# A change to a kernel

A Trainium2 kernel in Tile for eight cores. Each change is traced through the code before it is run; then its result is given, and at the end why.

## The inputs

From the reference program:

~~~python
D_MODEL = 1024
BATCH = 1
SEQ = 512
DEPTH = 1
CONV_CH = D_MODEL // 2
CONV_WIDTH = 31
N_HEADS = 8
HEAD_DIM = 64
ATTN_WIDTH = N_HEADS * HEAD_DIM
D_FF = ((8 * D_MODEL // 3 + 255) // 256) * 256
Q_BLOCK = 128
EPS = 1e-6
COL_SIZES = (2 * CONV_CH,
             ATTN_WIDTH,
             ATTN_WIDTH,
             ATTN_WIDTH,
             N_HEADS,
             D_MODEL,
             D_MODEL)
IN_COLS = sum(COL_SIZES)
COL_SPLITS = tuple(int(s) for s in np.cumsum(COL_SIZES)[:-1])
kernel_name = "hybrid_conformer_conv_fox_attention_swiglu"
_drawn_inputs = setup_float32
def setup_float32(seed: int = 0) -> dict:
    key = jax.random.key(0)
    ks = jax.random.split(key, 20)
    f32 = jnp.float32
    def nrm(k, shape, fan_in):
        return jax.random.normal(k, shape, f32) * fan_in ** -0.5
    def gain(k, shape):
        return 1.0 + 0.02 * jax.random.normal(k, shape, f32)
    return {
        "x": jax.random.normal(ks[0], (BATCH, SEQ, D_MODEL), f32),
        "g_mix": gain(ks[1], (DEPTH, D_MODEL)),
        "w_in": nrm(ks[2], (DEPTH, D_MODEL, IN_COLS), D_MODEL),
        "b_forget": jax.random.uniform(ks[3], (DEPTH, N_HEADS), f32, 2.0, 5.0),
        "w_dw": nrm(ks[4], (DEPTH, CONV_WIDTH, CONV_CH), CONV_WIDTH),
        "b_dw": 0.02 * jax.random.normal(ks[5], (DEPTH, CONV_CH), f32),
        "g_conv_ln": gain(ks[6], (DEPTH, CONV_CH)),
        "b_conv_ln": 0.02 * jax.random.normal(ks[7], (DEPTH, CONV_CH), f32),
        "w_conv_out": nrm(ks[8], (DEPTH, CONV_CH, D_MODEL), CONV_CH),
        "g_q": gain(ks[9], (DEPTH, HEAD_DIM)),
        "g_k": gain(ks[10], (DEPTH, HEAD_DIM)),
        "w_attn_out": nrm(ks[11], (DEPTH, ATTN_WIDTH, D_MODEL), ATTN_WIDTH),
        "w_out": nrm(ks[12], (DEPTH, D_MODEL, D_MODEL), D_MODEL),
        "g_ffn": gain(ks[13], (DEPTH, D_MODEL)),
        "w_ffn_in": nrm(ks[14], (DEPTH, D_MODEL, 2 * D_FF), D_MODEL),
        "w_ffn_out": nrm(ks[15], (DEPTH, D_FF, D_MODEL), D_FF),
    }
def setup_float32(seed=0):
    import zlib
    import numpy as np
    out = dict(_drawn_inputs(seed))
    spreads = {}
    factors = {'g_mix': 5.522,
     'b_dw': 10.492,
     'g_conv_ln': 20.209,
     'b_conv_ln': 48.698,
     'g_q': 8.0,
     'g_k': 8.0,
     'g_ffn': 10.351}
    for name, (base, spread) in spreads.items():
        noise = np.random.default_rng([zlib.crc32(name.encode()), seed]).standard_normal(out[name].shape)
        drawn = base * np.exp(spread * noise) if base else spread * noise
        out[name] = __import__('jax').numpy.asarray(drawn.astype(out[name].dtype))
    for name, factor in factors.items():
        out[name] = (out[name] * factor).astype(out[name].dtype)
    return out
def setup_inputs():
    return {k: jnp.asarray(v).astype(jnp.bfloat16) for k, v in setup_float32(0).items()}
~~~

## The kernel

This version passes the check below. Parts that the changes do not touch are left out, as marked.

~~~python
import concourse.bass as bass
from concourse import mybir
AF = mybir.ActivationFunctionType
ALU = mybir.AluOpType
AX = mybir.AxisListType
BF = mybir.dt.bfloat16
# ... lines 7 to 12 stand in the diff
        self.buf, self.shadow, self.steps = buf, shadow, steps
    def _then(self, f):
        return _View(self.buf, f(self.shadow), self.steps + [f])
    def __getitem__(self, k):
        return self._then(lambda a: a[k])
    def rearrange(self, *a, **k):
        return self._then(lambda t: t.rearrange(*a, **k))
    def unsqueeze(self, n):
        return self._then(lambda t: t.unsqueeze(n))
    def real(self):
        a = self.buf.bank
        for f in self.steps:
            a = f(a)
        return a
class _Buf:
    def __init__(self, name):
        self.name, self.bank, self.slot = name, None, None
        self.ops = []
def _box(ap):
    shape, pat = ap.shape, ap.ap
# ... lines 33 to 35 left out
        return (0, 1 << 30, 0, 1 << 30)
    ps = pat[0][0]
    p0, f0 = divmod(off, ps)
    f1 = f0 + sum(abs(s) * (n - 1) for s, n in pat[1:])
# ... lines 40 to 46 stand in the diff
        self.s = s
    def __enter__(self):
        self.s.group = self
# ... lines 50 to 56 stand in the diff
        self.acc = {}
        self.av = {}
        self.free = {}
        self.group = None
        self.bias = 0.0
    def ps(self, shape=(128, 512), dt=None):
        b = _Buf(f"ps{len(self.ops)}")
        n = 1
        for d in shape[1:]:
            n *= d
        def first(a):
            a = a[0:shape[0], 0:n]
            if len(shape) == 3:
                a = a.rearrange("p (a b) -> p a b", b=shape[2])
            elif len(shape) == 4:
                a = a.rearrange("p (a b c) -> p a b c", b=shape[2], c=shape[3])
            return a
        return _View(b, first(self.banks[0]), [first])
    def add(self, eng, cost, fn, outs, ins, xfer=0.0):
        if self.group is not None and self.group.eng == eng:
            op = self.group
            op.cost += cost
            op.fn.append(fn)
# ... lines 80 to 86 stand in the diff
                op.eng = eng
        for ap, w in [(a, True) for a in outs] + [(a, False) for a in ins]:
            if isinstance(ap, _View):
                key, box = ap.buf, None
                if ap.buf not in op.bufs:
                    op.bufs.append(ap.buf)
                if not ap.buf.ops or ap.buf.ops[-1] is not op:
                    ap.buf.ops.append(op)
            else:
                key, box = ap.tensor.name, _box(ap)
                if key not in self.acc:
                    op.wt = max(op.wt, self.av.get(key, 0.0))
                elif not w:
                    op.wt = max(op.wt, self.av.get(key, 0.0))
            lst = self.acc.setdefault(key, [])
# ... lines 102 to 112 stand in the diff
    def rec(self, name, eng, cost):
        sched = self
        class R:
            def __getattr__(self, meth):
                def call(*a, **k):
                    outs, ins = [], []
                    a = list(a)
                    if "out" in k:
                        outs.append(k["out"])
                        rest = a
                    else:
                        outs.append(a[0])
                        rest = a[1:]
                    if k.get("accum_out") is not None:
                        outs.append(k["accum_out"])
                    for v in list(rest) + [v for n, v in k.items() if n not in ("out", "accum_out")]:
                        if isinstance(v, _View) or (hasattr(v, "tensor") and hasattr(v, "ap")):
                            ins.append(v)
                    def fn():
                        r = lambda v: v.real() if isinstance(v, _View) else v
                        getattr(eng, meth)(*[r(v) for v in a], **{n: r(v) for n, v in k.items()})
# ... lines 134 to 202 stand in the diff
    n = 1
    for d in sh[1:]:
        n *= d
    return n
def _slow(aps):
    return any(isinstance(a, _View) or a.dtype == F32 for a in aps)
def _cost(eng):
    def pe(m, outs, ins, k):
        return max(_n(outs[0]), 24) * 0.00042 * (4 if _slow(ins[:1]) else 1) + 0.002
    def act(m, outs, ins, k):
        if m == "dma_start":
            return 0.1
        return 0.06 + 0.00083 * _n(outs[0]) + 0.093 * (len(outs) > 1 or len(ins) > 1)
    def dve(m, outs, ins, k):
        n = max([_n(outs[0])] + [_n(i) for i in ins])
        if _slow(outs + ins):
# ... lines 219 to 225 stand in the diff
        return 0.1
    return dict(PE=pe, ACT=act, DVE=dve, POOL=pool, SP=sp)[eng]
def input_shard_spec():
    return {
# ... lines 230 to 234 left out
def kernel(tc, ins, outs):
    nc = tc.nc
    PE, ACT, DVE, POOL, SP = nc.tensor, nc.scalar, nc.vector, nc.gpsimd, nc.sync
    from contextlib import ExitStack
    with ExitStack() as es:
        cst = es.enter_context(tc.sbuf_pool(name="cst", bufs=1))
        class wk:
            n = 0
            @staticmethod
            def tile(shape, dt, name):
                wk.n += 1
                return cst.tile(shape, dt, name=f"{name}_{wk.n}")
        pp = es.enter_context(tc.psum_pool(name="pp", bufs=1))
        es.enter_context(tc.manual_schedule())
        banks = [pp.tile([128, 512], F32, name=f"bank{i}") for i in range(8)]
        S = Sched(banks[:7])
        ps = S.ps
        x = ins["x"][0]
        xs = [cst.tile([128, 1024], BF, name=f"xs{i}") for i in range(4)]
        gm = cst.tile([128, 8], BF, name="gm")
# ... lines 255 to 262 stand in the diff
            v = win[:, :, base:base + step * n].rearrange("p k (j c) -> p k j c", c=step)
            return v[:, :, :, bass.ds(pid * width, width)]
        wqkv = cst.tile([128, 8, 192], BF, name="wqkv")
# ... lines 266 to 271 stand in the diff
        SP.dma_start(out=wgate[:].rearrange("p k (j c) -> p k j c", j=2), in_=cols(2568, 1024, 2, 128))
        wao = cst.tile([128, 8, 128], BF, name="wao")
        SP.dma_start(out=wao[0:64], in_=ins["w_attn_out"][0].rearrange("(r c) f -> c r f", c=64))
        wco = cst.tile([128, 8, 128], BF, name="wco")
        SP.dma_start(out=wco[0:64], in_=ins["w_conv_out"][0].rearrange("(r c) f -> c r f", c=64))
        wo = cst.tile([128, 1024], BF, name="wo")
        SP.dma_start(out=wo[:], in_=ins["w_out"][0])
        wfi = [cst.tile([128, 8, 352], BF, name=f"wfi{j}") for j in range(2)]
        w1 = ins["w_ffn_in"][0].rearrange("(k p) (j f) -> p k j f", p=128, j=2)
        wfo = cst.tile([128, 2, 1024], BF, name="wfo")
# ... lines 282 to 297 stand in the diff
        ppid = POOL.partition_id()
        POOL.affine_select(out=J[:], in_=J[:], pattern=[[1, 384]], base=-128, channel_multiplier=-1,
                           compare_op=ALU.not_equal, fill=1.0)
        ident = J[:, 128:256]
        bf_b = cst.tile([128, 1], BF, name="bf_b")
        gqk = cst.tile([128, 1], BF, name="gqk")
        gf8 = cst.tile([8, 128], BF, name="gf8")
        POOL.dma_start(out=bf_b[:], in_=ins["b_forget"][0:1, bass.ds(ppid, 1)].partition_broadcast(128))
        POOL.dma_start(out=gqk[0:64], in_=ins["g_q"][0].rearrange("(p o) -> p o", o=1))
        POOL.dma_start(out=gqk[64:128], in_=ins["g_k"][0].rearrange("(p o) -> p o", o=1))
        tri = cst.tile([128, 128], F32, name="tri")
        POOL.affine_select(out=tri[:], in_=ones[:], pattern=[[1, 128]], base=0, channel_multiplier=-1,
# ... lines 310 to 331 stand in the diff
        g32 = cst.tile([128, 32], F32, name="g32")
        gsum = cst.tile([128, 4, 32], F32, name="gsum")
# ... lines 334 to 345 stand in the diff
            POOL.tensor_copy(selr[:, 1], J[:, bass.ds(ppid * 32, 32)])
            DVE.tensor_reduce(s16[:], ident.rearrange("k (r m) -> k m r", r=8), axis=AX.X, op=ALU.add)
            DVE.memset(sel[:], 0.0)
            for b in range(2):
                DVE.tensor_scalar(sel[:, b, b::2], s16[:], 0.5, None, op0=ALU.mult)
            DVE.tensor_reduce(g32[:], ident.rearrange("k (r m) -> k m r", r=4), axis=AX.X, op=ALU.add)
            for q in range(4):
                DVE.tensor_copy(gsum[:, q], g32[:])
        ssx = cst.tile([128, 4], F32, name="ssx")
        rsx = cst.tile([128, 4], F32, name="rsx")
# ... lines 356 to 370 stand in the diff
            DVE.tensor_scalar(dg[:], ident, rsx[:, i:i + 1], None, op0=ALU.mult)
            for hf in range(2):
# ... lines 373 to 415 stand in the diff
            DVE.tensor_scalar(gq8[0:64], gqk[0:64], 0.125, None, op0=ALU.mult)
# ... lines 417 to 424 stand in the diff
                ACT.activation(junk[:, j], p[:, j * 64:(j + 1) * 64], AF.Square, scale=0.125,
                               accum_out=ss[:, j:j + 1])
            rstd(ss[:], ss[:])
# ... lines 428 to 438 stand in the diff
                i = 2 * h + b
                n = 128 * (i + 1)
                s = ps()
                PE.matmul(s[:, 0:n], qa[:, i * 128:(i + 1) * 128], ka[:, 0:n], start=True, stop=False)
                PE.matmul(s[:, n - 128:n], ident, mask[:], start=False, stop=True)
# ... lines 444 to 447 left out
                ACT.activation(P[:, 0:n], s[:, 0:n], AF.Exp, bias=nm[:, 0:1], accum_out=rsum[:])
                DVE.reciprocal(rsum[:], rsum[:])
                dg = wk.tile([128, 128], BF, name="dga")
                DVE.tensor_scalar(dg[:], ident, rsum[:, 0:1], None, op0=ALU.mult)
                t = ps()
# ... lines 453 to 464 stand in the diff
            for n, shp, dt in (("sa", [128, 8, 4], F32), ("oe", [128, 8, 128], BF), ("ce", [128, 8, 128], BF),
                               ("wor", [128, 2, 1024], BF), ("he", [128, 8, 256], BF), ("ffr", [128, 2, 1024], BF),
                               ("fa", [128, 8, 256], BF)):
                rx[f"{n}{h}"] = cst.tile(shp, dt, name=f"{n}{h}")
        cc = es.enter_context(tc.collective(replica_groups=GRP, shared_outs=[t[:] for t in rx.values()], sems=len(rx)))
        slots = dict(zip(rx, cc.sems))
        def xchg(name, in_ap, **pat):
            out_ap = rx[name][:]
            def fn():
# ... lines 474 to 476 left out
            S.add("POOL", 0.1, fn, [out_ap], [in_ap], xfer=byt / 360e3)
            return rx[name]
        def gather(name, src):
            return xchg(name, src, repeat="R p f -> S p R f")
        D = cst.tile([128, 16, 64], BF, name="D")
        cv = cst.tile([128, 3], F32, name="cv")
        def conv_consts():
            DVE.tensor_copy(cw[32:35, 64:128], cw[32:35, 0:64])
            p = ps((128, 35))
            PE.matmul(p[:], cw[:], J[0:35, 128:163], start=True, stop=True)
            w2c = cst.tile([128, 16], BF, name="w2c")
            DVE.tensor_scalar(w2c[:], p[:, 0:16], 0.5, None, op0=ALU.mult)
            DVE.tensor_scalar(cv[:, 1:3], p[:, 33:35], 0.5, None, op0=ALU.mult)
            DVE.tensor_tensor(D[:], w2c[:].unsqueeze(2).to_broadcast([128, 16, 64]),
# ... lines 491 to 498 stand in the diff
            DVE.scalar_tensor_tensor(a2[0:64, lo:lo + 256], tg[:], 1.0, p[0:64, :], op0=ALU.add, op1=ALU.mult)
            DVE.tensor_copy(a2[64:128, lo - 1:lo + 255], a2[0:64, lo:lo + 256])
        def conv(h):
            p = ps((128, 2, 64))
            for q in range(2):
                for j in range(16):
                    kk = 128 if j < 15 else 64
                    o = 2 * j + h * 256 + q * 128
                    PE.matmul(p[:, q], a2[0:kk, o:o + 128], D[0:kk, j], start=(j == 0), stop=False)
                PE.matmul(p[:, q], onesb[32:33, :], cw[32:33, 0:64], start=False, stop=True)
            st = cst.tile([128, 4], F32, name=f"st{h}")
            junk = wk.tile([128, 2, 64], BF, name="junkq")
            DVE.tensor_reduce(st[:, 0:2], p[:], axis=AX.X, op=ALU.add)
            for q in range(2):
                ACT.activation(junk[:, q], p[:, q], AF.Square, accum_out=st[:, 2 + q:3 + q])
            return p, gather(f"sa{h}", st[:])
        def conv_ln(h, p, sa):
            tot = wk.tile([128, 4], F32, name="tot")
            DVE.tensor_reduce(tot[:], sa[:].rearrange("p r f -> p f r"), axis=AX.X, op=ALU.add)
            mv = wk.tile([128, 3, 2], F32, name="mv")
            DVE.tensor_scalar(mv[:, 0], tot[:, 0:2], 1.0 / 512, None, op0=ALU.mult)
            DVE.tensor_tensor(mv[:, 2], mv[:, 0], mv[:, 0], op=ALU.mult)
            DVE.scalar_tensor_tensor(mv[:, 1], tot[:, 2:4], 1.0 / 512, mv[:, 2], op0=ALU.mult, op1=ALU.subtract)
            DVE.tensor_scalar(mv[:, 1], mv[:, 1], 0.0, EPS, op0=ALU.max, op1=ALU.add)
            POOL.tensor_tensor(mv[:, 1], mv[:, 1], mhalf[:, 0:2], op=ALU.pow)
            z = wk.tile([128, 2, 64], BF, name="z")
            for q in range(2):
                DVE.tensor_scalar(z[:, q], p[:, q], mv[:, 0, q:q + 1], mv[:, 1, q:q + 1], op0=ALU.subtract, op1=ALU.mult)
            zt = ps((128, 128))
            for q in range(2):
                PE.matmul(zt[q * 64:(q + 1) * 64, :], z[:, q], ident, start=True, stop=True)
            u = wk.tile([128, 128], F32, name="u")
            DVE.tensor_scalar(u[:], zt[:], cv[:, 1:2], cv[:, 2:3], op0=ALU.mult, op1=ALU.add)
            t = wk.tile([128, 128], F32, name="tu")
            ACT.activation(t[:], zt[:], AF.Tanh, scale=cv[:, 1:2], bias=cv[:, 2:3])
            cm = cst.tile([128, 128], BF, name=f"cm{h}")
            DVE.scalar_tensor_tensor(cm[:], t[:], 1.0, u[:], op0=ALU.add, op1=ALU.mult)
            return cm
        def gates(h):
# ... lines 538 to 546 stand in the diff
            mT = cst.tile([128, 256], BF, name=f"mT{h}")
            yp = [ps((128, 2, 128)), ps((128, 2, 128))]
            for w, ev, j in ((wco, ce, 0), (wao, oe, 1)):
                with S.bundle():
                    for r in range(8):
                        for b in range(2):
                            sl = slice(b * 64, (b + 1) * 64)
                            PE.matmul(yp[b][:, j], w[sl, r], ev[sl, r], start=(r == 0), stop=(r == 7))
            for b in range(2):
                bs = slice(b * 128, (b + 1) * 128)
                u = wk.tile([128, 2, 128], BF, name="um")
                DVE.scalar_tensor_tensor(u[:], tg[:, :, bs], 1.0, yp[b][:], op0=ALU.add, op1=ALU.mult)
# ... lines 559 to 561 left out
            return ap2d[:, b::2]
        def rs_out(h, tag, lhs_of, rhs_of, nk):
            part = cst.tile([128, 2, 1024], BF, name=f"{tag}p{h}")
# ... lines 565 to 577 stand in the diff
            terms = []
            if h is not None:
                terms += [(selr[:, b], xs[2 * h + b]) for b in range(2)]
            def go(lo, items, last):
                with S.bundle():
                    for n, (w, v) in enumerate(items):
                        for cq in range(4):
                            PE.matmul(acc[cq * 32:(cq + 1) * 32, :], w, v[:, cq * 256:(cq + 1) * 256],
                                      start=(lo + n == 0), stop=(last and n == len(items) - 1))
# ... lines 587 to 589 left out
            return acc
        gff = cst.tile([128, 8], F32, name="gff")
        def gff_load():
            p = ps((128, 8))
            PE.matmul(p[:], gf8[:], J[0:8, 128:136], start=True, stop=True)
            DVE.tensor_copy(gff[:], p[:])
        def norm2(h, rcv):
            acc = shard_sum(rcv, h)
            x2 = cst.tile([128, 256], F32, name=f"x2{h}")
            DVE.tensor_copy(x2[:], acc[:])
            junk = wk.tile([128, 256], BF, name="junk2")
# ... lines 601 to 607 stand in the diff
            DVE.tensor_scalar(v[:], g[:], 1.0 / 1024, EPS, op0=ALU.mult, op1=ALU.add)
            POOL.tensor_tensor(v[:], v[:], mhalf[:, 0:1], op=ALU.pow)
            dg = wk.tile([128, 128], BF, name="dg2")
            DVE.tensor_scalar(dg[:], ident, v[:, 0:1], None, op0=ALU.mult)
            t = ps((128, 2, 4, 32))
            for c2 in range(2):
                PE.matmul(t[:, c2], x2b[:, c2 * 128:(c2 + 1) * 128], dg[:], start=True, stop=True)
            hm = cst.tile([128, 8, 32], BF, name=f"hm{h}")
            DVE.tensor_tensor(hm[:].rearrange("p (q c) m -> p q c m", c=2), t[:].rearrange("p c q m -> p q c m"),
                              gff[:].rearrange("p (q c) -> p q c", c=2).unsqueeze(3).to_broadcast([128, 4, 2, 32]),
                              op=ALU.mult)
            he = gather(f"he{h}", hm[:].rearrange("p k m -> p (k m)"))
            return x2, he
        def ffn_in(h, he):
            hv = he[:].rearrange("p r (k m) -> p r k m", k=8)
            f = cst.tile([128, 3, 256], BF, name=f"f{h}")
            for m in range(3):
# ... lines 625 to 633 stand in the diff
                DVE.scalar_tensor_tensor(s[0:mm], t[0:mm], 1.0, p[0:mm, 0], op0=ALU.add, op1=ALU.mult)
                DVE.tensor_tensor(f[0:mm, m], s[0:mm], p[0:mm, 1], op=ALU.mult)
            return f
        def ffn_out(h, f):
            def lhs(k, b):
                return shard_cols(f[0:128 if k < 2 else 96, k], b)
            def rhs(k, ch):
                return (wfo[:, k] if k < 2 else wfo2[:])[:, ch * 512:(ch + 1) * 512]
            return rs_out(h, "ff", lhs, rhs, 3)
        def final(h, rcv, x2):
            acc = shard_sum(rcv)
            fin = cst.tile([128, 256], BF, name=f"fin{h}")
            DVE.tensor_tensor(fin[:], acc[:], x2[:], op=ALU.add)
            fa = gather(f"fa{h}", fin[:])
            for cq in range(4):
                dst = outs[0][0, h * 256:(h + 1) * 256, cq * 256:(cq + 1) * 256].rearrange("(r m) c -> m r c", m=32)
                (SP if cq % 2 else ACT).dma_start(out=dst, in_=fa[cq * 32:(cq + 1) * 32])
        def wout(h, mT):
            return rs_out(h, "wo", lambda k, b: shard_cols(mT[:], b), lambda k, ch: wo[:, ch * 512:(ch + 1) * 512], 1)
        wrm = cst.tile([128, 512], BF, name="wrm")
        nc.vector.memset(wrm[:], 0.0)
        def warm(n):
            for _ in range(n):
                nc.tensor.matmul(banks[7][:], wrm[:, 0:128], wrm[:], start=True, stop=True)
        def late_load(dst, src, after):
            DVE.tensor_copy(dst[0:1, 0:1] if len(dst.shape) == 2 else dst[0:1, 0, 0:1], after)
            S.add("SP", 0.1, lambda: nc.sync.dma_start(out=dst, in_=src), [dst], [], xfer=128 * _n(dst) * 2 / 360e3)
        S.bias = 10.0
# ... lines 662 to 664 left out
        rstd(rsx[:, 0:2], ssx[:, 0:2])
        rstd(rsx[:, 2:4], ssx[:, 2:4])
        DVE.tensor_copy(gmf[:], gm[:])
        qk_gains()
# ... lines 669 to 675 stand in the diff
        oe0 = gather("oe0", om0[:])
        conv_consts()
        glu(0)
# ... lines 679 to 681 left out
        for w in (wao, wco):
            DVE.tensor_copy(w[64:128], w[0:64])
        for j in range(2):
            for k in range(0, 8, 4):
                late_load(wfi[j][:, k:k + 4],
                          w1[:, k:k + 4, j, bass.ds(pid * 352, 352)], om0[0:1, 0:1])
        late_load(wfo[:], w2[0:256, :].rearrange("(m p) f -> p m f", p=128), cm0[0:1, 0:1])
        late_load(wfo2[:], w2[256:352, :], cm0[0:1, 0:1])
        tg0 = gates(0)
        mT0 = merge(0, tg0, oe0, ce0)
# ... lines 692 to 701 stand in the diff
        c1 = conv(1)
        cm1 = conv_ln(1, *c1)
        ce1 = gather("ce1", cm1[:])
        om1 = attn(1)
        oe1 = gather("oe1", om1[:])
        tg1 = gates(1)
# ... lines 708 to 713 stand in the diff
        warm(10)
        pe_t = 4.0
        for o in S.run():
            if o.eng == "PE":
                gap = o.start - pe_t
                if gap > 0.4:
                    warm(int(gap * 0.6 / 0.216))
# ... lines 721 to 723 stand in the diff
~~~

## The check

Each version is built for the chip and then run in the instruction-level simulator with its race detector on. The run must end, and the outputs must be finite and agree with the reference within bounds. A version can fail by a data race, a semaphore race, a deadlock, NaN or inf, wrong values, a read of memory that it has not written, or a refusal by the build. The simulator fills memory that was never written with NaN and refuses most reads of bytes that still belong to an earlier tile. Tile gives a tile its slot at its first write; tiles of one tag take their slots in the order in which the code first writes them, while other ready work may be reordered; a deadlock over slots is found when the kernel is built. The race detector takes semaphore waits and drains, with what follows from them, as order. Queue order serves between TensorE's matmuls and transposes, except in the row-tile case below; on another engine it does not order a compute instruction's write after an earlier compute instruction's read, whatever the distance. It also counts as data races, when nothing orders them, two engines on one PSUM bank and 32-partition quadrant, reads included; two matmuls from different row tiles of one tiling mode into one bank and quadrant; and two Pool instructions in which different Q7 cores both read or both write the same 16 partitions, the cores being counted from each operand's start partition. A wait on an engine's compute instruction covers its earlier compute instructions. Most reads of SBUF or PSUM bytes last written under another tensor's name are refused, padding included.

## Change 1, to the kernel above

~~~diff
--- before.py
+++ after.py
@@ -7,6 +7,7 @@
 F32 = mybir.dt.float32
 EPS = 1e-6
 ALL8 = ("core_a", "core_b", "hbm")
+DEBUG = True
 GRP = [list(range(8))]
 class _View:
     def __init__(self, buf, shadow, steps):
@@ -40,7 +41,7 @@
     return (p0, p0 + pat[0][1] - 1, f0, f1)
 class _Op:
     __slots__ = ("eng", "cost", "fn", "preds", "succs", "bufs", "prio", "left", "start", "end", "ready", "xfer", "idx",
-                 "bias", "wt")
+                 "bias", "wt", "alts")
 class _Bundle:
     eng = None
     def __init__(self, s):
@@ -50,7 +51,6 @@
     def __exit__(self, *a):
         self.s.group = None
 class Sched:
-    LAT = 0.2
     def __init__(self, banks):
         self.banks = banks
         self.ops = []
@@ -80,7 +80,7 @@
         else:
             op = _Op()
             op.eng, op.cost, op.fn, op.preds, op.succs, op.bufs = eng, cost, [fn], set(), set(), []
-            op.xfer, op.idx, op.bias, op.wt = xfer, len(self.ops), self.bias, 0.0
+            op.xfer, op.idx, op.bias, op.wt, op.alts = xfer, len(self.ops), self.bias, 0.0, None
             self.ops.append(op)
             if self.group is not None:
                 self.group = op
@@ -102,11 +102,16 @@
             for o, ob, ow in lst:
                 if o is op:
                     continue
-                if ow or w or (box is None and o.eng != eng):
+                if ow or w or (box is None and (o.eng != eng or o.alts or eng == "ANY")):
                     if box is None or (box[0] <= ob[1] and ob[0] <= box[1] and box[2] <= ob[3] and ob[2] <= box[3]):
                         op.preds.add(o)
                         o.succs.add(op)
             lst.append((op, box, w))
+        return op
+    def either(self, outs, ins, alts):
+        r = lambda v: v.real() if isinstance(v, _View) else v
+        op = self.add("ANY", min(c for c, _ in alts.values()), None, outs, ins)
+        op.alts = {e: (c, (lambda f=f: f(r))) for e, (c, f) in alts.items()}
         return op
     def bundle(self):
         return _Bundle(self)
@@ -134,69 +139,73 @@
                     return sched.add(name, cost(meth, outs, ins, k), fn, outs, ins)
                 return call
         return R()
+    def lat(self, a, b):
+        if a == b:
+            return dict(PE=0.0, DVE=0.07, ACT=0.06).get(a, 0.1)
+        return 0.27 if a == "PE" else (0.23 if b == "PE" else 0.15)
     def run(self):
         ops = self.ops
         for o in reversed(ops):
-            lat = o.xfer + self.LAT
-            o.prio = o.cost + max([lat + s.prio for s in o.succs], default=0.0)
+            o.prio = o.cost + max([o.xfer + (0.9 if o.xfer else 0) + 0.2 + s.prio for s in o.succs], default=0.0)
         for o in ops:
             o.prio += o.bias
-            o.left, o.ready = len(o.preds), o.wt
-        engs = sorted({o.eng for o in ops})
+            o.left = len(o.preds)
+        engs = ("PE", "ACT", "DVE", "POOL", "SP")
         free = {e: self.free.get(e, 0.0) for e in engs}
         ready = {e: [] for e in engs}
+        def arrive(o):
+            for e in (o.alts or {o.eng: 0}):
+                t = max([o.wt] + [p.end + (0.0 if p.xfer else self.lat(p.eng, e)) for p in o.preds])
+                ready[e].append((t, o))
         for o in ops:
             if not o.left:
-                ready[o.eng].append(o)
-        slot_t = [0.0] * len(self.banks)
-        slot_used = [None] * len(self.banks)
+                arrive(o)
+        nb = len(self.banks)
+        slot_t, slot_used = [0.0] * nb, [None] * nb
         dma = self.free.get("DMA", 0.0)
-        order = []
-        n = len(ops)
-        while len(order) < n:
+        done = 0
+        while done < len(ops):
             best = None
             for e in engs:
-                for o in ready[e]:
-                    t = max(free[e], o.ready)
+                for r, o in ready[e]:
+                    t = max(free[e], r)
                     need = [b for b in o.bufs if b.slot is None]
                     if need:
-                        av = sorted((slot_t[i], i) for i in range(len(self.banks)) if slot_used[i] is None)
+                        av = sorted(slot_t[i] for i in range(nb) if slot_used[i] is None)
                         if len(av) < len(need):
                             continue
-                        t = max(t, av[len(need) - 1][0])
-                    key = (round(t / 0.12), -o.prio, t, o.idx)
+                        t = max(t, av[len(need) - 1])
+                    fin = t + (o.alts[e][0] if o.alts else 0.0)
+                    key = (round(t / 0.1), -o.prio, fin, o.idx)
                     if best is None or key < best[0]:
-                        best = (key, o, t, need)
+                        best = (key, o, t, need, e)
             assert best is not None, "no PSUM bank for any ready op"
-            _, o, t, need = best
+            _, o, t, need, e = best
             for b in need:
-                av = sorted((slot_t[i], i) for i in range(len(self.banks)) if slot_used[i] is None)
-                b.slot = av[0][1]
+                b.slot = min((slot_t[i], i) for i in range(nb) if slot_used[i] is None)[1]
                 b.bank = self.banks[b.slot]
                 slot_used[b.slot] = b
-            o.start = t
-            o.end = t + o.cost
-            free[o.eng] = o.end
-            ready[o.eng].remove(o)
-            fin = o.end
+            if o.alts:
+                o.cost, fn = o.alts[e]
+                o.fn = [fn]
+            o.eng, o.start, o.end = e, t, t + o.cost
+            free[e] = o.end
+            for q in engs:
+                ready[q] = [x for x in ready[q] if x[1] is not o]
             if o.xfer:
-                dma = max(dma, o.end + 0.37) + o.xfer
-                fin = dma + 0.6
+                dma = max(dma, o.end + 0.4) + o.xfer
+                o.end = dma + (0.5 if e == "POOL" else 0.9)
+            o.left = None
+            done += 1
             for b in o.bufs:
-                if all(x.left is None or x is o for x in b.ops):
+                if all(x.left is None for x in b.ops):
                     slot_used[b.slot] = None
-                    slot_t[b.slot] = fin + self.LAT
-            o.left = None
-            order.append((o, dict(b=[(b, b.bank) for b in o.bufs])))
+                    slot_t[b.slot] = o.end + 0.2
             for s in o.succs:
                 s.left -= 1
-                lat = 0.06 if s.eng == o.eng else self.LAT
-                if s.eng == o.eng == "PE":
-                    lat = 0.0
-                s.ready = max(s.ready, fin + lat)
                 if s.left == 0:
-                    ready[s.eng].append(s)
-        self.order = sorted((o for o, _ in order), key=lambda o: (o.start, o.idx))
+                    arrive(s)
+        self.order = sorted(ops, key=lambda o: (o.start, o.idx))
         return self.order
 def _n(ap):
     sh = (ap.shadow if isinstance(ap, _View) else ap).shape
@@ -219,7 +228,7 @@
             return 0.065 + 0.00104 * n
         return 0.065 + n * (0.00026 if m in ("tensor_copy", "memset", "tensor_scalar") else 0.0006)
     def pool(m, outs, ins, k):
-        if k.get("op") == ALU.pow:
+        if ALU.pow in (k.get("op"), k.get("op1")):
             return 0.35 + 0.159 * _n(outs[0])
         return 0.12 + 0.001 * _n(outs[0])
     def sp(m, outs, ins, k):
@@ -255,8 +264,11 @@
         win = ins["w_in"][0].rearrange("(p k) f -> p k f", k=8)
         SP.dma_start(out=xs[0][:], in_=x[0:128, :])
         ACT.dma_start(out=xs[1][:], in_=x[128:256, :])
+        SP.dma_start(out=xs[2][:], in_=x[256:384, :])
         ACT.dma_start(out=gm[:], in_=ins["g_mix"][0].rearrange("(p k) -> p k", k=8))
-        ACT.dma_start(out=xs[2][:], in_=x[256:384, :])
+        tiny = cst.tile([128, 1], F32, name="tiny")
+        DVE.memset(tiny[:], 1.0)
+        ACT.activation(tiny[:], tiny[:], AF.Softplus)
         ACT.dma_start(out=xs[3][:], in_=x[384:512, :])
         pid = SP.partition_id()
         def cols(base, step, n, width):
@@ -266,6 +278,14 @@
         SP.dma_start(out=wqkv[:].rearrange("p k (j c) -> p k j c", j=3), in_=cols(1024, 512, 3, 64))
         wf = cst.tile([128, 8, 8], BF, name="wf")
         SP.dma_start(out=wf[:], in_=win[:, :, 2560:2568])
+        cw = cst.tile([35, 128], BF, name="cw")
+        DVE.memset(cw[:], 0.0)
+        wd = ins["w_dw"][0]
+        SP.dma_start(out=cw[0:15, :].rearrange("j (t c) -> j t c", t=2),
+                     in_=wd[0:30, bass.ds(pid * 64, 64)].rearrange("(j t) c -> j t c", t=2))
+        SP.dma_start(out=cw[15:16, 0:64], in_=wd[30:31, bass.ds(pid * 64, 64)])
+        for j, n in enumerate(("b_dw", "g_conv_ln", "b_conv_ln")):
+            SP.dma_start(out=cw[32 + j:33 + j, 0:64], in_=ins[n][0:1, bass.ds(pid * 64, 64)])
         wag = cst.tile([128, 8, 128], BF, name="wag")
         SP.dma_start(out=wag[:].rearrange("p k (j c) -> p k j c", j=2), in_=cols(0, 512, 2, 64))
         wgate = cst.tile([128, 8, 256], BF, name="wgate")
@@ -282,16 +302,12 @@
         wfo2 = cst.tile([96, 1024], BF, name="wfo2")
         w2 = ins["w_ffn_out"][0]
         J = cst.tile([128, 384], BF, name="J")
-        cw = cst.tile([35, 128], BF, name="cw")
         mhalf = cst.tile([128, 4], F32, name="mhalf")
-        epow = cst.tile([128, 4], F32, name="epow")
         onesb = cst.tile([64, 128], BF, name="onesb")
         mask = cst.tile([128, 128], BF, name="mask")
         ones = cst.tile([128, 128], F32, name="ones")
         DVE.memset(J[:], 0.0)
-        DVE.memset(cw[:], 0.0)
         DVE.memset(mhalf[:], -0.5)
-        DVE.memset(epow[:], 2.718281828459045)
         DVE.memset(onesb[:], 1.0)
         DVE.memset(mask[:], 0.0)
         DVE.memset(ones[:], 1.0)
@@ -310,22 +326,26 @@
                            compare_op=ALU.is_ge, fill=0.0)
         POOL.affine_select(out=mask[:], in_=mask[:], pattern=[[-1, 128]], base=0, channel_multiplier=1,
                            compare_op=ALU.is_ge, fill=-1e30)
-        wd = ins["w_dw"][0]
-        POOL.dma_start(out=cw[0:15, :].rearrange("j (t c) -> j t c", t=2),
-                       in_=wd[0:30, bass.ds(ppid * 64, 64)].rearrange("(j t) c -> j t c", t=2))
-        POOL.dma_start(out=cw[15:16, 0:64], in_=wd[30:31, bass.ds(ppid * 64, 64)])
-        def late_smalls():
-            for j, n in enumerate(("b_dw", "g_conv_ln", "b_conv_ln")):
-                nPOOL.dma_start(out=cw[32 + j:33 + j, 0:64], in_=ins[n][0:1, bass.ds(ppid * 64, 64)])
-            nPOOL.dma_start(out=gf8[:], in_=ins["g_ffn"][0].rearrange("(k p) -> k p", k=8))
-        nPOOL = POOL
-        S.free.update(POOL=6.0, DMA=0.0, SP=14.0, ACT=2.0, DVE=2.0)
-        for t, a in ((xs[0], 3.0), (xs[1], 3.5), (xs[2], 5.0), (xs[3], 5.5), (gm, 5.0), (wqkv, 7.5), (wf, 7.9),
-                     (wag, 9.5), (wgate, 12.5), (wao, 13.2), (wco, 14.0), (wo, 14.8), (bf_b, 7.0), (gqk, 8.0),
-                     (cw, 10.0), (gf8, 12.0), (J, 3.0), (tri, 5.0), (mask, 5.0)):
+        POOL.dma_start(out=gf8[:], in_=ins["g_ffn"][0].rearrange("(k p) -> k p", k=8))
+        S.free.update(POOL=5.0, DMA=0.0, SP=12.0, ACT=2.0, DVE=2.0, PE=4.0)
+        for t, a in ((xs[0], 2.95), (xs[1], 3.75), (xs[2], 4.5), (xs[3], 5.3), (gm, 4.5), (wqkv, 7.5), (wf, 8.0),
+                     (wag, 9.7), (wgate, 12.6), (wao, 13.3), (wco, 14.0), (wo, 14.8), (bf_b, 5.0), (gqk, 6.5),
+                     (cw, 8.5), (gf8, 7.0), (J, 2.2), (tri, 5.0), (mask, 5.0)):
             S.av[t[:].tensor.name] = a
         PE, ACT, DVE, POOL, SP = (S.rec(n, e, _cost(n)) for n, e in
                                   (("PE", PE), ("ACT", ACT), ("DVE", DVE), ("POOL", POOL), ("SP", SP)))
+        cD, cA = _cost("DVE"), _cost("ACT")
+        def copy(out, in_, scale=None):
+            sc = [] if scale is None else [scale]
+            def dve(r):
+                if scale is None:
+                    nc.vector.tensor_copy(r(out), r(in_))
+                else:
+                    nc.vector.tensor_scalar(r(out), r(in_), scale, None, op0=ALU.mult)
+            def act(r):
+                nc.scalar.activation(r(out), r(in_), AF.Copy, **({} if scale is None else {"scale": scale}))
+            S.either([out], [in_] + sc, dict(DVE=(cD("tensor_copy", [out], [in_], {}), dve),
+                                             ACT=(cA("activation", [out], [in_] + sc, {}), act)))
         identf = cst.tile([128, 128], F32, name="identf")
         s16 = cst.tile([128, 16], F32, name="s16")
         sel = cst.tile([128, 2, 32], BF, name="sel")
@@ -334,12 +354,12 @@
         m64 = cst.tile([128, 64], BF, name="m64")
         selr = cst.tile([128, 2, 32], BF, name="selr")
         wfp = cst.tile([128, 8, 1], BF, name="wfp")
-        ka = cst.tile([67, 512], BF, name="ka")
-        qa = cst.tile([67, 512], BF, name="qa")
+        ka = cst.tile([66, 512], BF, name="ka")
+        qa = cst.tile([66, 512], BF, name="qa")
         a2 = cst.tile([128, 544], BF, name="a2")
         def constants():
             DVE.tensor_copy(identf[:], ident)
-            DVE.memset(qa[64:67, :], 1.0)
+            DVE.memset(qa[64:66, :], 1.0)
             DVE.memset(a2[:, 0:30], 0.0)
             DVE.tensor_add(m64[:], J[:, 128:192], J[:, 192:256])
             POOL.tensor_copy(selr[:, 0], J[:, bass.ds(ppid * 32 + 128, 32)])
@@ -356,15 +376,16 @@
         hT = cst.tile([128, 8, 512], BF, name="hT")
         gmb = gm[:].unsqueeze(2)
         def rstd(out, ss):
-            DVE.tensor_scalar(out, ss, EPS, None, op0=ALU.add)
-            POOL.tensor_tensor(out, out, mhalf[:, 0:out.shape[1]], op=ALU.pow)
+            POOL.scalar_tensor_tensor(out, ss, EPS, mhalf[:, 0:out.shape[1]], op0=ALU.add, op1=ALU.pow)
         def sumsq(i):
             junk = wk.tile([128, 1024], BF, name="junkx")
-            if i % 2:
-                DVE.scalar_tensor_tensor(junk[:], xs[i][:], 1.0 / 1024, xs[i][:], op0=ALU.mult, op1=ALU.mult,
-                                         accum_out=ssx[:, i:i + 1])
-            else:
-                ACT.activation(junk[:], xs[i][:], AF.Square, scale=1.0 / 32, accum_out=ssx[:, i:i + 1])
+            acc = ssx[:, i:i + 1]
+            def dve(r):
+                nc.vector.scalar_tensor_tensor(junk[:], xs[i][:], 1.0 / 1024, xs[i][:], op0=ALU.mult, op1=ALU.mult,
+                                               accum_out=acc)
+            def act(r):
+                nc.scalar.activation(junk[:], xs[i][:], AF.Square, scale=1.0 / 32, accum_out=acc)
+            S.either([junk[:], acc], [xs[i][:]], dict(DVE=(1.135, dve), ACT=(1.04, act)))
         gmf = cst.tile([128, 8], F32, name="gmf")
         def prep(i):
             dg = wk.tile([128, 128], BF, name="dgx")
@@ -373,43 +394,37 @@
                 p = ps((128, 4, 128))
                 for k in range(4):
                     PE.matmul(p[:, k], xs[i][:, (hf * 4 + k)::8], dg[:], start=True, stop=True)
-                if hf and i % 2:
-                    for k in range(4, 8):
-                        ACT.activation(hT[:, k, i * 128:(i + 1) * 128], p[:, k - 4], AF.Copy, scale=gmf[:, k:k + 1])
-                else:
-                    DVE.tensor_tensor(hT[:, hf * 4:hf * 4 + 4, i * 128:(i + 1) * 128], p[:],
-                                      gmb[:, hf * 4:hf * 4 + 4].to_broadcast([128, 4, 128]), op=ALU.mult)
+                out = hT[:, hf * 4:hf * 4 + 4, i * 128:(i + 1) * 128]
+                def dve(r, p=p, hf=hf, out=out):
+                    nc.vector.tensor_tensor(out, r(p[:]), gmb[:, hf * 4:hf * 4 + 4].to_broadcast([128, 4, 128]),
+                                            op=ALU.mult)
+                def act(r, p=p, hf=hf, out=out):
+                    for k in range(4):
+                        nc.scalar.activation(out[:, k], r(p[:, k]), AF.Copy, scale=gmf[:, hf * 4 + k:hf * 4 + k + 1])
+                S.either([out], [p[:], gmf[:]], dict(DVE=(0.6, dve), ACT=(1.0, act)))
         def forget():
             POOL.tensor_copy(wfp[:], wf[:, :, bass.ds(ppid, 1)])
             fp = ps((128, 4))
             for i in range(4):
                 for k in range(8):
                     PE.matmul(fp[:, i:i + 1], hT[:, k, i * 128:(i + 1) * 128], wfp[:, k], start=(k == 0), stop=(k == 7))
-            z = cst.tile([128, 4], F32, name="fz")
-            DVE.tensor_scalar(z[:], fp[:], bf_b[:, 0:1], None, op0=ALU.add)
-            nz = cst.tile([128, 4], F32, name="fnz")
-            DVE.scalar_tensor_tensor(nz[:], z[:], -1.0, z[:], op0=ALU.mult, op1=ALU.min)
-            e = cst.tile([128, 4], F32, name="fe")
-            POOL.tensor_tensor(e[:], epow[:], nz[:], op=ALU.pow)
-            ACT.activation(e[:], e[:], AF.Ln, bias=1.0)
-            L = cst.tile([128, 2, 4], F32, name="fL")
-            DVE.scalar_tensor_tensor(L[:, 0], z[:], 0.0, e[:], op0=ALU.min, op1=ALU.subtract)
-            POOL.memset(L[:, 1, 0:1], 0.0)
-            for i in range(3):
-                DVE.tensor_add(L[:, 1, i + 1:i + 2], L[:, 1, i:i + 1], L[:, 0, i:i + 1])
+            nb = cst.tile([128, 1], F32, name="nb")
+            DVE.tensor_scalar(nb[:], bf_b[:], -1.0, None, op0=ALU.mult)
+            L = cst.tile([128, 4], F32, name="fL")
+            ACT.activation(L[:], fp[:], AF.Softplus, scale=-1.0, bias=nb[:, 0:1])
             c = ps((128, 4))
-            PE.matmul(c[:], tri[:], L[:, 0], start=True, stop=False)
-            PE.matmul(c[:], ones[:], L[:, 1], start=False, stop=True)
-            cs = cst.tile([128, 4, 3], BF, name="cs")
-            r1 = cst.tile([128, 4], F32, name="fr1")
-            DVE.tensor_scalar(cs[:, :, 0], c[:], -1.0, None, op0=ALU.mult)
-            DVE.scalar_tensor_tensor(r1[:], c[:], -1.0, cs[:, :, 0], op0=ALU.mult, op1=ALU.subtract)
-            DVE.tensor_copy(cs[:, :, 1], r1[:])
-            DVE.tensor_tensor(cs[:, :, 2], r1[:], cs[:, :, 1], op=ALU.subtract)
-            kp = ps()
-            for i in range(4):
-                PE.matmul(kp[64:67, i * 128:(i + 1) * 128], cs[:, i], ident, start=True, stop=True)
-            DVE.tensor_copy(ka[64:67, :], kp[64:67, :])
+            with S.bundle():
+                PE.matmul(c[:], tri[:], L[:], start=True, stop=False)
+                for i in range(1, 4):
+                    PE.matmul(c[:, i:4], ones[:], L[:, 0:4 - i], start=False, stop=(i == 3))
+            cs = cst.tile([128, 4, 2], BF, name="cs")
+            DVE.tensor_copy(cs[:, :, 0], c[:])
+            DVE.tensor_tensor(cs[:, :, 1], c[:], cs[:, :, 0], op=ALU.subtract)
+            for h in range(2):
+                kp = ps((128, 256))
+                for i in range(2):
+                    PE.matmul(kp[64:66, i * 128:(i + 1) * 128], cs[:, 2 * h + i], ident, start=True, stop=True)
+                copy(ka[64:66, h * 256:(h + 1) * 256], kp[64:66, :])
         vs = cst.tile([128, 4, 64], BF, name="vs")
         gq8 = cst.tile([128, 1], F32, name="gq8")
         def qk_gains():
@@ -417,8 +432,9 @@
             DVE.tensor_copy(gq8[64:128], gqk[64:128])
         def qkv(i):
             p = ps((128, 192))
-            for k in range(8):
-                PE.matmul(p[:], hT[:, k, i * 128:(i + 1) * 128], wqkv[:, k], start=(k == 0), stop=(k == 7))
+            with S.bundle():
+                for k in range(8):
+                    PE.matmul(p[:], hT[:, k, i * 128:(i + 1) * 128], wqkv[:, k], start=(k == 0), stop=(k == 7))
             ss = wk.tile([128, 2], F32, name="ssqk")
             junk = wk.tile([128, 2, 64], BF, name="junkq")
             for j in range(2):
@@ -428,11 +444,11 @@
             qn = wk.tile([128, 2, 64], F32, name="qn")
             DVE.tensor_tensor(qn[:], p[:, 0:128].rearrange("p (j c) -> p j c", j=2),
                               ss[:].unsqueeze(2).to_broadcast([128, 2, 64]), op=ALU.mult)
-            DVE.tensor_copy(vs[:, i], p[:, 128:192])
+            copy(vs[:, i], p[:, 128:192])
             t = ps((128, 128))
             PE.matmul(t[:], qn[:].rearrange("p j c -> p (j c)"), identf[:], start=True, stop=True)
-            DVE.tensor_scalar(qa[0:64, i * 128:(i + 1) * 128], t[0:64, :], gq8[0:64, 0:1], None, op0=ALU.mult)
-            DVE.tensor_scalar(ka[0:64, i * 128:(i + 1) * 128], t[64:128, :], gq8[64:128, 0:1], None, op0=ALU.mult)
+            copy(qa[0:64, i * 128:(i + 1) * 128], t[0:64, :], gq8[0:64, 0:1])
+            copy(ka[0:64, i * 128:(i + 1) * 128], t[64:128, :], gq8[64:128, 0:1])
         def attn(h):
             op = ps((128, 128))
             for b in range(2):
@@ -453,12 +469,12 @@
                 for j in range(i + 1):
                     PE.matmul(t[:, j * 128:(j + 1) * 128], P[:, j * 128:(j + 1) * 128], dg[:], start=True, stop=True)
                 PT = wk.tile([128, 512], BF, name="PT")
-                ACT.activation(PT[:, 0:n], t[:, 0:n], AF.Copy)
+                copy(PT[:, 0:n], t[:, 0:n])
                 for j in range(i + 1):
                     PE.matmul(op[b * 64:(b + 1) * 64, :], vs[:, j], PT[:, j * 128:(j + 1) * 128],
                               start=(j == 0), stop=(j == i))
             om = cst.tile([128, 128], BF, name=f"om{h}")
-            DVE.tensor_copy(om[:], op[:])
+            copy(om[:], op[:])
             return om
         rx = {}
         for h in range(2):
@@ -491,8 +507,9 @@
                               m64[:].unsqueeze(1).to_broadcast([128, 16, 64]), op=ALU.mult)
         def glu(h):
             p = ps((128, 256))
-            for k in range(8):
-                PE.matmul(p[:], wag[:, k], hT[:, k, h * 256:(h + 1) * 256], start=(k == 0), stop=(k == 7))
+            with S.bundle():
+                for k in range(8):
+                    PE.matmul(p[:], wag[:, k], hT[:, k, h * 256:(h + 1) * 256], start=(k == 0), stop=(k == 7))
             tg = wk.tile([64, 256], BF, name="tg")
             ACT.activation(tg[:], p[64:128, :], AF.Tanh, scale=0.5)
             lo = 30 + h * 256
@@ -538,9 +555,10 @@
             tg = cst.tile([128, 2, 256], BF, name=f"tgab{h}")
             p = ps((128, 2, 256))
             for j in range(2):
-                for k in range(8):
-                    PE.matmul(p[:, j], wgate[:, k, j * 128:(j + 1) * 128], hT[:, k, h * 256:(h + 1) * 256],
-                              start=(k == 0), stop=(k == 7))
+                with S.bundle():
+                    for k in range(8):
+                        PE.matmul(p[:, j], wgate[:, k, j * 128:(j + 1) * 128], hT[:, k, h * 256:(h + 1) * 256],
+                                  start=(k == 0), stop=(k == 7))
             ACT.activation(tg[:], p[:], AF.Tanh, scale=0.5)
             return tg
         def merge(h, tg, oe, ce):
@@ -565,13 +583,10 @@
             for b in range(2):
                 for ch in range(2):
                     p = ps()
-                    for k in range(nk):
-                        PE.matmul(p[:], lhs_of(k, b), rhs_of(k, ch), start=(k == 0), stop=(k == nk - 1))
-                    dst = part[:, b, ch * 512:(ch + 1) * 512]
-                    if ch:
-                        DVE.tensor_copy(dst, p[:])
-                    else:
-                        ACT.activation(dst, p[:], AF.Copy)
+                    with S.bundle():
+                        for k in range(nk):
+                            PE.matmul(p[:], lhs_of(k, b), rhs_of(k, ch), start=(k == 0), stop=(k == nk - 1))
+                    copy(part[:, b, ch * 512:(ch + 1) * 512], p[:])
             return xchg(f"{tag}r{h}", part[:], rearrange="R (S p) b c -> S (R p) b c")
         def shard_sum(rcv, h=None):
             acc = ps((128, 256))
@@ -601,7 +616,7 @@
             ss = wk.tile([128, 1], F32, name="ss2")
             ACT.activation(junk[:], acc[:], AF.Square, accum_out=ss[:])
             x2b = wk.tile([128, 256], BF, name="x2b")
-            ACT.activation(x2b[:], acc[:], AF.Copy)
+            copy(x2b[:], acc[:])
             g = ps((128, 1))
             PE.matmul(g[:], gsum[:].rearrange("p a b -> p (a b)"), ss[:], start=True, stop=True)
             v = wk.tile([128, 1], F32, name="v2")
@@ -625,9 +640,10 @@
                 mm = 128 if m < 2 else 96
                 p = ps((128, 2, 256))
                 for j in range(2):
-                    for k in range(8):
-                        o = m * 128
-                        PE.matmul(p[0:mm, j], wfi[j][:, k, o:o + mm], hv[:, :, k, :], start=(k == 0), stop=(k == 7))
+                    o = m * 128
+                    with S.bundle():
+                        for k in range(8):
+                            PE.matmul(p[0:mm, j], wfi[j][:, k, o:o + mm], hv[:, :, k, :], start=(k == 0), stop=(k == 7))
                 t = wk.tile([128, 256], BF, name="tf")
                 ACT.activation(t[0:mm], p[0:mm, 0], AF.Tanh, scale=0.5)
                 s = wk.tile([128, 256], F32, name="sf")
@@ -669,7 +685,6 @@
         for i in range(4):
             prep(i)
         forget()
-        S.add("POOL", 2.0, late_smalls, [cw[32:35, 0:64], gf8[:]], [])
         qkv(0)
         qkv(1)
         om0 = attn(0)
@@ -692,10 +707,11 @@
         r0 = wout(0, mT0)
         gff_load()
         x20, he0 = norm2(0, r0)
+        S.bias = 0.0
         f0 = ffn_in(0, he0)
         q0 = ffn_out(0, f0)
         final(0, q0, x20)
-        S.bias = 0.0
+        S.bias = 4.0
         qkv(2)
         qkv(3)
         glu(1)
@@ -708,6 +724,7 @@
         mT1 = merge(1, tg1, oe1, ce1)
         r1 = wout(1, mT1)
         x21, he1 = norm2(1, r1)
+        S.bias = 0.0
         f1 = ffn_in(1, he1)
         q1 = ffn_out(1, f1)
         final(1, q1, x21)
@@ -721,3 +738,7 @@
                 pe_t = o.end
             for fn in o.fn:
                 fn()
+        if DEBUG:
+            for o in S.order:
+                print("OP", o.eng, round(o.start, 2), round(o.cost, 2), o.idx)
+            print("END", max(o.end for o in S.order))
~~~

### Trace

**Step 1. Inventory, in diff order.**
- `DEBUG = True` is added; `_Op` gains `alts`; `LAT` goes.
- - `add` sets `op.alts` and widens the PSUM read-read rule. `either` is new and records an op under "ANY".
- `run` is rewritten: `lat`, `arrive`, choice of engine, bank release.
- The Pool cost reads `op1`.
- The `xs[2]` load moves to SP. `tiny` gets a memset and a Softplus.
- The `cw` memset and loads move to SP; `epow` goes; the `gf8` load moves earlier on Pool; `late_smalls` goes.
- `copy` is new. `ka` and `qa` shrink from 67 to 66 rows.
- `rstd` becomes one Pool `scalar_tensor_tensor`. `sumsq` and `prep` use `either`.
- `forget` is rewritten with Softplus and a two-term split.
- Bundles go round several matmul chains; evacuations become `copy`; biases change; prints are added at the end.

**Step 2. Does `either` lose a dependency?** The op is added with eng "ANY". For a `_View`, `box` is None, and a read after a read gets an edge when `(o.eng != eng or o.alts or eng == "ANY")`.
- ANY after ANY: the last term is true.
- ACT after ANY, before `run`: `o.eng` is "ANY", so the first term is true.
- Setting `alts` after `add` returns therefore loses nothing.

In `qkv`, the Square ops on ACT, the `qn` multiply on DVE and `copy(vs[:, i], p[:, 128:192])` all read one bank. Each pair that may land on different engines has an edge in this scheduler.

**Step 3. Closures.** `lambda f=f: f(r)` binds each function. In `prep` the loop variables are bound by `p=p, hf=hf, out=out`; in `sumsq` and `copy` every call has its own frame. `r` resolves a `_View` to its bank and returns an SBUF access pattern unchanged. `o.cost, fn = o.alts[e]; o.fn = [fn]` leaves a list for the last loop to call. The names hold.

**Step 4. Is the emission order still legal?** It sorts by `(o.start, o.idx)`. A successor's time is at least `p.end + lat`, and for an `xfer` op `o.end` already includes the DMA time. PE to PE has lat 0, but every cost is positive, so its start is strictly later. For a bank, `slot_t = o.end + 0.2` is set once every op in `b.ops` has `left` None, and `o.left = None` now comes before that test. Readers on different engines are chained, so the last one scheduled ends last. The next owner starts after it and is emitted after it. An ANY op sits in several `ready` lists and is removed from all of them.

**Step 5. Can the seven banks run out?** The assert fires only if every ready op lacks a bank. Banks held while waiting for work that needs another bank:
- `fp`, early, waiting for `prep`;
- `op` in `attn`;
- the two `yp` in `merge`, waiting for the other gather;
- `acc` of `norm2`, whose xs part can start early.

`s`, `kp`, conv's `p` and the `t` of `attn` and `qkv` release without a new bank. For half 0, acc0, acc1, op0 and two `yp` make 5, leaving 2. Eight would need both halves' `yp` and both `op` open together; then ce1 would have to arrive before oe0, although bias 10 against 4 favours half 0. Unlikely, not excluded on paper.

**Step 6. Bundles.** The first matmul makes the op and the rest merge. `shard_cols` only slices, so no other engine's op is recorded inside the new bundles. A merged op could form a cycle only through an op made within the bundle, and there is none.

**Step 7. `cw` and `gf8`: who writes before the read?** `DVE.memset(cw[:], 0.0)` precedes the SP loads in the code, and those go to rows 0–14, row 15 columns 0:64, and rows 32–34 columns 0:64. The rest stays zero. `conv_consts` copies columns 64:128 of rows 32:35 as before. `pid` is defined before `cols`, above these loads. `gf8` is fully loaded by Pool before `gff_load`. With `late_smalls` gone, no scheduler edge on these loads is left, but they are issued before all recorded work and Tile tracks the bytes.

**Step 8. `forget`, signs.** Before: L = log sigmoid(z), and the key rows were −cumsum(L). Now L = softplus(−fp − b) with `scale=-1.0, bias=nb`, and nb = −b, so L = −log sigmoid(z); `cs` takes `c` without a sign. The signs agree.

Block sums: `c[:, i:4] += ones·L[:, 0:4-i]`.
- i=1 adds L0, L1, L2 to columns 1, 2, 3.
- i=2 adds L0, L1 to columns 2, 3.
- i=3 adds L0 to column 3.

Column 3 gets L0+L1+L2, column 0 nothing extra, as before. The first matmul covers all four columns with start, so the later ones find their bits set and add.

**Step 9. Two terms for three.** hi plus lo in bf16 gives about 16 bits. With b in 2..5 the cumulated value is some tens, so the residue is below 0.001 in the logits. `qa[64:66]` is memset to ones, `ka[64:66]` is filled in two halves of 256 columns, and the matmul takes 66 rows of both. No unwritten row 66 is left. The second `kp` matmul's start clears bits, not data, and nothing accumulates there.

**Step 10. Operand rules.** `copy(ka[0:64,..], t[64:128,:], gq8[64:128,0:1])` on ACT has its scale on the input's start partition and in fp32. ACT reads PSUM and writes SBUF, which the Trainium skill's PSUM page allows. Copy with a `[P,1]` scale already stood in the old `prep`. Pool's `scalar_tensor_tensor` has only SBUF operands starting at partition 0, so each Q7 core stays in its own 16 partitions and the in-place `rstd(ss, ss)` crosses no core. Pow already ran on Pool in `tensor_tensor`; the skill does not say whether it is accepted as `op1` here.

**Step 11. Softplus.** Its inputs are finite: `tiny` is memset to 1.0, and `fp` and `nb` are written. The skill's ScalarE page names some functions and ends the list with an ellipsis; Softplus is not named. If it lacked a table the build would refuse. No printed line settles this.

**Step 12. Weighing.** Dependencies, banks, signs and written bytes close. What remains is whether Softplus and the fused Pool pow are accepted (a refusal), and, further off, a bank shortage in the scheduler. The riskiest new access is an evacuation whose engine is picked late, on a bank that other engines read; Step 2 found an edge for each such pair. The forecast is a pass, with a refusal by the build as the main alternative.

Verdict before the run: it passes the check (chance of passing: 68 in 100).

### Result

The version was refused by the build.

~~~text
ValueError: I-350: Engine Pool is invalid for TensorScalarPtr instruction. Must be DVE. A scalar_tensor_tensor runs only on the Vector engine (DVE), and the compiler refuses the program. Use nc.vector.scalar_tensor_tensor
~~~

## Trying a fix

The message refuses a `scalar_tensor_tensor` on Pool: it becomes a `TensorScalarPtr` instruction, which only DVE may run. The change brought this in at the line `POOL.scalar_tensor_tensor(out, ss, EPS, mhalf[...], op0=ALU.add, op1=ALU.pow)` of `rstd`, called for `ssx` twice and by every `qkv`. Steps 10 and 12 doubted only `pow` as `op1`; the engine itself is the fault. The repair has to add EPS on an allowed engine and leave the power on Pool, where `tensor_tensor` with `ALU.pow` passed before. Moving the fused instruction to DVE would leave it open whether DVE takes `pow`. The other printed `scalar_tensor_tensor` calls all go to DVE, the closure in `sumsq` included, so only this line needs mending.

~~~diff
--- before.py
+++ after.py
@@ -377,5 +377,6 @@
         gmb = gm[:].unsqueeze(2)
         def rstd(out, ss):
-            POOL.scalar_tensor_tensor(out, ss, EPS, mhalf[:, 0:out.shape[1]], op0=ALU.add, op1=ALU.pow)
+            DVE.tensor_scalar(out, ss, EPS, None, op0=ALU.add)
+            POOL.tensor_tensor(out, out, mhalf[:, 0:out.shape[1]], op=ALU.pow)
         def sumsq(i):
             junk = wk.tile([128, 1024], BF, name="junkx")
~~~

Both instructions stood in the passing version, and `norm2` and `conv_ln` still use the same Pool power. `add` chains them through the overlap on `out`, and Tile sees the same bytes, so no race is added. The extra DVE step shifts the planned order, which could alter the PSUM bank allocation slightly. The larger risk is Softplus, whose acceptance by the build and simulator no message has shown; this first refusal may have hidden it. Chance of passing: 66 in 100.

The patched version passed the check.

The run confirms that the split is accepted, and Softplus, the late-chosen engines and the bundles passed with it; the patched version was not run on a chip. The patch cures the fault for the check. It gives up the fused op in `rstd` and puts DVE work before each Pool power again. "doubted only `pow` as `op1`" is false of Step 12, which doubted Softplus and a bank shortage too.

## Why change 1 failed

The rule is one of instruction form, and the message itself supplies it: Pool does not take this fused op, whatever its operands. `S.rec` offers no protection, since its `fn` does no more than `getattr(eng, meth)(...)` on the engine that the code names. Before the change, `rstd` kept within the rule by two plain ops, an add on DVE and a power on Pool. The message does not say which caller of `rstd` raised it; all use the same form.

On a chip. The build refuses this version, so no program exists and nothing reaches a chip.

The trace in hindsight. Step 10 went wrong. It checked that "Pool's `scalar_tensor_tensor` has only SBUF operands starting at partition 0" and then asked only whether pow is accepted as `op1`. That Pool takes the instruction at all was assumed. Step 12 named a refusal of the "fused Pool pow", so the place was found, but for the wrong reason. Step 1 is wrong in a detail that decided nothing: it has the `cw` memset move to SP, but `DVE.memset(cw[:], 0.0)` stays on DVE and only the loads change engine, as Step 7 has it.

The printed code held a warning. The earlier `rstd` was split between `DVE.tensor_scalar` and `POOL.tensor_tensor`, and every other printed `scalar_tensor_tensor` goes to the Vector engine. The printed compute calls on Pool before the change are only `tensor_tensor`, `tensor_copy`, `memset` and `affine_select`.

Step 11's doubt about Softplus is answered by the pass: the patched version keeps it. Step 5's feared shortage of banks did not occur in that version, though its count was too narrow: both `acc`, both halves' `yp` and one `op` already hold seven banks, and that `op` still needs one for its next `s`.

Step 9 also took the cumulated value too small. It looked only at b in 2..5, but the factor `'g_mix': 5.522` gives the forget projection a spread of about 5.5, so the sum over 512 positions reaches some hundreds and the residue of two terms can be a few thousandths, not below 0.001. The patched version keeps the two terms and passed, so this did not decide the result.

To carry over. When a change fuses two ops and leaves the result on Pool, check that Pool accepts that instruction before checking its operands: `scalar_tensor_tensor` is refused there, while `tensor_tensor` with pow is built.
